# A change to a kernel

A Trainium2 kernel in raw Bass. Each change is traced through the code before it is run; then its result is given, and at the end why.

## The inputs

From the reference program:

~~~python
D_MODEL = 1024
BATCH = 1
SEQ = 256
DEPTH = 2
CHUNK = 64
N_MIXERS = 2
MLSTM_HEADS = 4
MLSTM_DK = 128
MLSTM_DV = 256
CONV_W = 4
POOL_WINDOWS = (2, 4, 8, 16)
POOL_GROUPS = 4
POOL_GW = D_MODEL // POOL_GROUPS
MEM_LEN = 256
XATTN_HEADS = 4
XATTN_HD = D_MODEL // XATTN_HEADS
D_FF = 4 * D_MODEL
N_A = (DEPTH + 1) // 2
N_B = DEPTH // 2
ALPHA = (2 * DEPTH) ** 0.25
BETA = (8 * DEPTH) ** -0.25
LN_EPS = 1e-5
DEPTH_2 = 1
N_DIFF_HEADS = 4
DIFF_HEAD_DIM = 64
DIFF_WIDTH = N_DIFF_HEADS * 2 * DIFF_HEAD_DIM
N_MLA_HEADS = 4
MLA_NOPE_DIM = 128
MLA_ROPE_DIM = 64
MLA_QK_DIM = MLA_NOPE_DIM + MLA_ROPE_DIM
MLA_V_DIM = 128
MLA_Q_RANK = 384
MLA_KV_RANK = 256
MLA_WIDTH = N_MLA_HEADS * MLA_V_DIM
MIX_WIDTH = DIFF_WIDTH + MLA_WIDTH
IN_WIDTH = 3 * DIFF_WIDTH + MLA_Q_RANK + MLA_KV_RANK + MLA_ROPE_DIM
IN_SPLITS = [DIFF_WIDTH, 2 * DIFF_WIDTH, 3 * DIFF_WIDTH,
             3 * DIFF_WIDTH + MLA_Q_RANK, 3 * DIFF_WIDTH + MLA_Q_RANK + MLA_KV_RANK]
N_MOD = 6
EPS = 1e-6
def setup_inputs(seed=0):
    out = dict(first_inputs(seed))
    for name, value in second_inputs(seed + 1).items():
        if name != "x":
            out[name + "_2"] = value
    return out
def setup_inputs(seed=0):
    import zlib
    import numpy as np
    out = dict(_drawn_inputs(seed))
    spreads = {}
    factors = {'mlstm_norm_g': 8.0,
     'pool_scale': 8.0,
     'mlp_b1': 6.071,
     'mlp_b2': 3.276,
     'lambda_q1_2': 3.104,
     'g_q_lat_2': 4.933}
    for name, (base, spread) in spreads.items():
        noise = np.random.default_rng([zlib.crc32(name.encode()), seed]).standard_normal(out[name].shape)
        drawn = base * np.exp(spread * noise) if base else spread * noise
        out[name] = __import__('jax').numpy.asarray(drawn.astype(out[name].dtype))
    for name, factor in factors.items():
        out[name] = (out[name] * factor).astype(out[name].dtype)
    return out
~~~

## The kernel

This version passes the check below. Parts that the changes do not touch are left out, as marked.

~~~python
import math
from contextlib import ExitStack
import numpy as np
import concourse.bass as bass
from concourse import mybir
F32 = mybir.dt.float32
F32R = mybir.dt.float32r
ACT = mybir.ActivationFunctionType
ALU = mybir.AluOpType
AX = mybir.AxisListType.X
ALPHA = 4 ** 0.25
LN_EPS = 1e-5
EPS = 1e-6
NEG = -1e30
NR = 4
NS = 4
CH = 2048
# ... lines 18 to 25 stand in the diff
        self.sem, self.at, self.n = sem, {}, 0
    def add(self, key):
        self.n += 1
        assert self.at.setdefault(key, self.n) == self.n, key
        return self.sem
    def __getitem__(self, key):
        assert key in self.at or not Count.known, key
        return self.sem, self.at.get(key, 1)
class Steps:
    def __init__(self, sem):
        self.sem, self.n = sem, 0
    def add(self):
        self.n += 1
        return self.sem
    def now(self):
        return self.sem, self.n
class Dry:
    def then_inc(self, sem, by=1):
        return self
# ... lines 45 to 50 left out
    def add(name, src, a, b):
        out.append((name, src, a, b))
# ... lines 53 to 56 left out
        for kh in range(2):
# ... lines 58 to 61 left out
        for kh in range(2):
# ... lines 63 to 108 left out
def qup_parts(w, raw):
    r = raw[:, 0:1152].rearrange("p (k h c) -> p k h c", k=3, h=2)
    o = w[:, 0:1536].rearrange("p (k c) -> p k c", k=3)
    part = lambda a: o[:, :, a:a + 128].rearrange("p k (h c) -> p k h c", h=2)
# ... lines 113 to 116 left out
def build_program(nc, I, out):
    ctx = ExitStack()
    with ctx:
        def sb(name, shape, dt=F32):
            return ctx.enter_context(nc.sbuf_tensor(name, shape, dt))
        def sem(name):
            return ctx.enter_context(nc.semaphore(name))
        counts = []
        def count(name):
            counts.append(Count(sem(name)))
            return counts[-1]
        RAW = [sb(f"raw{i}", [128, CH]) for i in range(NR)]
        WH = [sb(f"wh{i}", [128, CH], F32R) for i in range(NS)]
        WL = [sb(f"wl{i}", [128, CH], F32R) for i in range(NS)]
        X = sb("X", [128, 2, 1024])
        U = sb("U", [128, 2, 1024])
        S = sb("S", [128, 8, 256])
        XS = sb("XS", [128, 8, 512], F32R)
        XH, XL = XS[:, :, 0:256], XS[:, :, 256:512]
        KV = sb("KV", [128, 4096])
        FHT = sb("FHT", [128, 1280], F32R)
        FLT = sb("FLT", [128, 1280], F32R)
        AR = sb("AR", [128, 8800])
        FH = [FHT[:, 512 * i:512 * i + 512] for i in range(2)]
# ... lines 141 to 147 stand in the diff
        WB = [ctx.enter_context(nc.psum_tensor(f"WB{i}", [128, 512], F32)) for i in range(4)]
        sm_at = {}
        def cols(key, n):
            if key not in sm_at:
                a = max((b for _, b in sm_at.values()), default=0)
                sm_at[key] = (a, a + n)
                assert a + n <= 352
# ... lines 155 to 169 stand in the diff
        GH = FH[0][:, :].rearrange("p (k c) -> p k c", k=8)
        GL = FL[0][:, :].rearrange("p (k c) -> p k c", k=8)
        DT = [AR[:, 384 * n:384 * n + 384] for n in range(2)]
        SC = [AR[:, 768 + 384 * n:1152 + 384 * n] for n in range(2)]
        JK = AR[:, 1536:1792]
        UC = cols("uc", 72)
        MH = cols("mh", 2)
        CACT = cols("cact", 8)
# ... lines 178 to 185 left out
        WM = TMP[:, 1536:2624]
# ... lines 187 to 213 left out
        TR = BV[1][:, 256:384].rearrange("p (n t c) -> p n t c", n=2, t=2)
# ... lines 215 to 221 left out
        chunks = chunk_list(I)
        mms = [n for n, c in enumerate(chunks) if c[0][0] not in ("ada", "pool")]
        N = {c[0]: n for n, c in enumerate(chunks)}
        M = {chunks[n][0]: m for m, n in enumerate(mms)}
        s_raw = [sem(f"raw_in{i}") for i in range(NR)]
# ... lines 227 to 237 stand in the diff
            count("act_" + n) for n in "front mlstm y ln xa mlp pool mod mix ffn".split())
        dve_zero, dve_front, dve_mlstm, dve_y, dve_ln, dve_xa, dve_mlp, dve_mod, dve_mix, dve_ffn = (
            count("dve_" + n) for n in "zero front mlstm y ln xa mlp mod mix ffn".split())
        po_front, po_mlstm, po_ln, po_mod, po_mix = (
            count("po_" + n) for n in "front mlstm ln mod mix".split())
        act_own, dve_own, po_own = (sem(n + "_own") for n in ("act", "dve", "po"))
        def tensor(e):
            used, holder = [0], [None] * 4
            def bank(key):
                i = used[0] % 4
                used[0] += 1
                if holder[i] is not None:
                    e.wait_ge(*freed.get(holder[i], (dve_own, 1)))
                holder[i] = key
                bank_of[key] = WB[i]
                return WB[i]
            def fm(m, a, b, off, o, xh=XH, xl=XL, hi=None, lo=None):
                H, L = WH[m % NS], WL[m % NS]
                at = lambda k: slice(k * b + off, k * b + off + 128)
                e.wait_ge(*w_hi[m])
# ... lines 258 to 261 left out
                e.wait_ge(*w_lo[m])
# ... lines 263 to 269 left out
            def wide(m, key):
                H, L = WH[m % NS], WL[m % NS]
# ... lines 272 to 280 left out
            def tm(m, a, b, c0, c1, o, t, k0, start, stop, xh=XH, xl=XL, hi=None, lo=None, pick=None, amid=None):
                tk = slice(128 * t, 128 * t + 128)
                pick = pick or (lambda w, k: w[:, k * b + c0:k * b + c1])
                H, L = WH[m % NS], WL[m % NS]
# ... lines 285 to 320 left out
            def pair(s, names, cnt, free):
                ms = [M[n] for n in names]
                def part(n, t, w, x, ks, wait=None, start=False, stop=False):
                    for k in ks:
                        if wait:
                            wait(k)
                        f = e.matmul(YB[n][:, 256 * t:256 * t + 256], x[:, k, 128 * t:128 * t + 128],
                                     w[ms[n] % NS][:, 256 * k:256 * k + 256], start=start and k == 0,
                                     stop=stop and k == 7)
                    return f
                def first(n, t):
                    hi = ln_hi(s, t) if n == 0 else None
                    e.wait_ge(*w_hi[ms[n]])
                    part(n, t, WH, XH, range(4), hi, start=True)
                    e.wait_ge(*w_lo[ms[n]])
                    part(n, t, WL, XH, range(4))
                    part(n, t, WH, XH, range(4, 8), hi)
                    part(n, t, WL, XH, range(4, 8))
# ... lines 339 to 345 left out
                for n in range(2):
                    first(n, 1)
                    key = ("pair",) + names[n]
                    part(n, 1, WH, XL, range(8), ln_lo(s, 1) if n == 0 else None, stop=True).then_inc(cnt.add(key))
                    ends[ms[n]] = cnt[key]
            def turn_pair(key, src, ready, cnt):
                W = bank(key)
                e.wait_ge(*ready)
                for f in range(2):
                    for t in range(2):
                        p = e.transpose(W[:, 256 * f + 128 * t:256 * f + 128 * t + 128],
                                        src[:, 256 * t + 128 * f:256 * t + 128 * f + 128], IDN[:, :])
                p.then_inc(cnt.add(key))
            def turn(key, src, ks, cnt):
                W = bank(key)
# ... lines 361 to 393 stand in the diff
                        p = fm(m, 8, 256, 128 * f, W[:, 256 * f:256 * f + 256])
# ... lines 395 to 407 stand in the diff
                    e.wait_ge(*dve_front["gates"])
                    for k in range(8):
                        e.matmul(W[0:64, 0:256], GL[:, k, :], XH[:, k, :], start=False, stop=False)
                    for k in range(8):
                        p = e.matmul(W[0:64, 0:256], GH[:, k, :], XL[:, k, :], start=False, stop=k == 7)
                    p.then_inc(pe_front.add("gates"))
            def panel(name, j, cnt):
                Ws = [bank((name, j, t)) for t in range(2)]
                for kh in range(2):
                    m = M[name, j, kh]
                    for t in range(2):
                        p = tm(m, 4, 512, 0, 512, Ws[t][:, :], t, 4 * kh, kh == 0, kh == 1)
                        if kh == 1:
                            p.then_inc(cnt.add((name, j, t)))
                    if kh == 0:
                        p.then_inc(cnt.add((name, j, "half")))
                    ends[m] = cnt[(name, j, "half") if kh == 0 else (name, j, 1)]
            for j in range(4):
# ... lines 426 to 440 stand in the diff
            def mt_lo(k):
                if k % 2 == 0:
                    e.wait_ge(*dve_mlstm["mt", k // 2])
            def keys(j):
                m, W = M["mk", j], bank(("mk", j))
                for f in range(2):
                    p = fm(m, 8, 256, 128 * f, W[:, 256 * f:256 * f + 256],
                           hi=mt_hi if j == f == 0 else None, lo=mt_lo if j == f == 0 else None)
                p.then_inc(pe_mlstm.add(("mk", j)))
                ends[m] = pe_mlstm["mk", j]
            def head_a(h):
                W = bank(("mb", h))
                e.wait_ge(d_tab, 32)
                e.wait_ge(*dve_front["gm"])
# ... lines 455 to 457 left out
                e.wait_ge(*act_front["qc", 1])
# ... lines 459 to 461 left out
            def head_c(h):
                C = SC[h % 2]
                e.wait_ge(*dve_mlstm["sc", h])
                e.wait_ge(*act_front["vo", 1, 1])
# ... lines 466 to 510 left out
            def ln_hi(s, t, k0=0):
                def wait(k):
# ... lines 513 to 519 left out
            def ln_lo(s, t, k0=0):
                n = 4 if by_row(s) else 2
                def wait(k):
# ... lines 523 to 544 left out
                def turned(h):
                    W = bank(("xt", i, h))
                    P = halves(PB[h % 2])
                    e.wait_ge(*dve_xa["p", i, h])
                    for m in range(2):
                        for t in range(2):
                            p = e.transpose(W[:, 256 * m + 128 * t:256 * m + 128 * t + 128],
                                            P[:, t, 128 * m:128 * m + 128], IDN[:, :])
                    p.then_inc(pe_xa.add(("t", i, h)))
# ... lines 554 to 803 left out
            def xo(b):
                if b < 2:
                    hi = lambda t, k: e.wait_ge(*act_mix["xd", b])
                    lo = lambda t, k: e.wait_ge(*dve_mix["xd", b])
                else:
                    hi = lambda t, k: e.wait_ge(*act_mix["mo", 2 * b - 4 + k])
                    lo = lambda t, k: e.wait_ge(*dve_mix["mo", 2 * b - 4 + k])
# ... lines 811 to 833 left out
            def down(js):
                def free(t, nb):
                    return dve_mix["gated", 1, nb] if t else dve_ffn["u", 0] if nb else act_ffn["g", 0]
                rows("down", js[0], [("down", n) for n in js],
                     [(halves(FH[n % 2]), halves(FL[n % 2]), 0, lambda t, k, n=n: e.wait_ge(*act_ffn["h", n]),
# ... lines 839 to 851 left out
        def scalar(e):
            at, steps_ = [0], Steps(act_own)
            def hi_to(m):
                while at[0] < len(mms) and at[0] <= m:
                    k = at[0]
                    at[0] += 1
                    n = mms[k]
                    name, _, a, b = chunks[n]
                    raw, w = RAW[n % NR], WH[k % NS]
                    e.wait_ge(*landed(n))
                    if k >= NS:
                        e.wait_ge(*ends.get(k - NS, (act_own, 1)))
                    if name[0] == "qup":
                        for o, s in qup_parts(w, raw):
                            f = e.copy(o, s)
                    else:
                        f = e.copy(w[:, 0:a * b], raw[:, 0:a * b])
# ... lines 869 to 919 stand in the diff
                for t in range(2):
                    W = bank_of.get(("vo", j, t), WB[0])
                    e.wait_ge(*pe_front["vo", j, t])
# ... lines 923 to 926 left out
                    f.then_inc(act_front.add(("vo", j, t)))
                    freed["vo", j, t] = act_front["vo", j, t]
                if j == 0 or j == 2:
# ... lines 930 to 947 stand in the diff
                W = bank_of.get(("mk", j), WB[0])
                e.wait_ge(*pe_mlstm["mk", j])
                e.copy(KT[:, 2 * j:2 * j + 2, :], halves(W[:, :])).then_inc(act_mlstm.add(("mk", j)))
                freed["mk", j] = act_mlstm["mk", j]
            def head_a(h):
                D = DT[h % 2]
                if h == 0:
                    e.wait_ge(*dve_front["uc"])
# ... lines 956 to 965 left out
            def mem_values(j):
                hi_to(M["mv", j, 1] + 3)
                for t in range(2):
                    W = bank_of.get(("mv", j, t), WB[0])
                    e.wait_ge(*pe_mlstm["mv", j, t])
                    e.copy(VM[:, t, 512 * j:512 * j + 512], W[:, :]).then_inc(act_mlstm.add(("mv", j, t)))
# ... lines 972 to 983 left out
            def y_blocks(q):
                for t in range(2):
                    W = bank_of.get(("y", t, q), WB[0])
                    e.wait_ge(*pe_turn["y", t, q])
                    for n in range(4):
                        k = 4 * q + n
                        f = e.activation((XH[:, k] if q else YH[:, k])[:, 128 * t:128 * t + 128],
                                         W[:, 128 * n:128 * n + 128], ACT.Identity,
                                         scale=PC[:, C_NG + k:C_NG + k + 1])
# ... lines 993 to 1000 left out
            def norm(s, g, b, between, amid=None):
                for t in range(2):
                    tk = slice(128 * t, 128 * t + 128)
                    for q in range(4):
# ... lines 1005 to 1008 left out
                        for n, k in enumerate((2 * q, 2 * q + 1)):
                            f = e.activation(S[:, k, tk], W[:, 128 * n:128 * n + 128], ACT.Identity,
                                             bias=b(k), scale=g(k))
# ... lines 1012 to 1020 left out
            def ln(i, j, m):
# ... lines 1022 to 1030 left out
            def part(key, o, ready, cnt, done):
                e.wait_ge(*ready)
                for f in range(2):
                    p = e.copy(o[:, 256 * f:256 * f + 256], bank_of.get(key + (f,), WB[0])[:, 256:512])
                p.then_inc(cnt.add(done))
# ... lines 1036 to 1060 left out
                def turned(h):
                    W = bank_of.get(("xt", i, h), WB[0])
                    e.wait_ge(*pe_xa["t", i, h])
                    if h > 0:
                        e.wait_ge(*pe_xa["v", i, h - 1])
                    e.copy(PT, W[:, :]).then_inc(act_xa.add(("pt", i, h)))
                    freed["xt", i, h] = act_xa["pt", i, h]
# ... lines 1068 to 1322 left out
            for t in range(2):
# ... lines 1324 to 1326 left out
                cs = slice(512, 1024)
                e.wait_ge(*dve_ffn["out", t, 1])
                e.dma_start(out[0, 128 * t:128 * t + 128, cs], U[:, t, cs]).then_inc(d_out1, 16)
        def vector(e):
            at, steps_ = [0, 0], Steps(dve_own)
            def step(f):
                f.then_inc(steps_.add())
                e.wait_ge(*steps_.now())
            def lo_to(m):
                while at[0] < len(chunks) and at[1] <= m:
# ... lines 1337 to 1340 left out
                    if name[0] == "ada":
                        _, k, c = name
                        acc = MOD[:, 2048 * c:2048 * c + 2048]
                        e.wait_ge(*landed(n))
                        if k == 0 and c == 0:
                            e.wait_ge(*act_front["cact"])
                            e.wait_ge(d_mod, 16)
                        if k > 0:
                            e.wait_ge(*w_ada[N["ada", k - 1, c]])
                        e.scalar_tensor_tensor(acc, raw[:, :], CACT[:, k:k + 1], acc, ALU.mult, ALU.add
                                               ).then_inc(w_ada.add(n))
# ... lines 1352 to 1356 left out
                    H, L = WH[m_ % NS], WL[m_ % NS]
                    e.wait_ge(*w_hi[m_])
# ... lines 1359 to 1363 left out
                    f.then_inc(w_lo.add(m_))
            e.memset(GH.bitcast(F32), 0.0)
            e.memset(GL.bitcast(F32), 0.0).then_inc(dve_zero.add("gates"))
# ... lines 1367 to 1398 stand in the diff
                    step(e.tensor_scalar(QC[:, k, :], QP[:, k, 0:256], cw(0), None, ALU.mult))
                    for n in range(1, 4):
                        p = e.scalar_tensor_tensor(QC[:, k, :], QP[:, k, n:n + 256], cw(n), QC[:, k, :],
                                                   ALU.mult, ALU.add)
# ... lines 1403 to 1425 stand in the diff
            step(e.tensor_tensor_scan(G[1], G[3], G[2], 0.0, ALU.mult, ALU.add))
            e.wait_ge(*dve_zero["gt"])
            step(e.tensor_tensor(GT[0:4, :], G[0], G[1], ALU.subtract))
            e.tensor_tensor_scan(G[4], GT[0:4, :], GT[0:4, :], 0.0, ALU.max, ALU.max
# ... lines 1430 to 1438 stand in the diff
                    W = bank_of.get("uv", WB[0])
                    e.wait_ge(*pe_front["uv"])
                    e.tensor_copy(UC.rearrange("p (t c) -> p t c", t=2),
                                  W[:, 0:128].rearrange("p (t c) -> p t c", t=2)[:, :, 0:36]
                                  ).then_inc(dve_front.add("uc"))
# ... lines 1444 to 1456 stand in the diff
                    e.tensor_tensor(XL[:, 2 * q:2 * q + 2, :], S[:, 2 * q:2 * q + 2, :],
                                    XH[:, 2 * q:2 * q + 2, :].bitcast(F32), ALU.subtract
                                    ).then_inc(dve_mlstm.add(("mt", q)))
            def decays(h):
# ... lines 1461 to 1463 left out
                if h == 0:
                    e.wait_ge(d_tab, 32)
                    e.wait_ge(*act_front["qc", 1])
# ... lines 1467 to 1482 left out
            def head_c(h):
                for t in range(2):
                    Y, w = YB[(2 * h + t) % 4], cols(("hc", h, t), 4)
                    em = UC[:, 36 * t + 32 + h:36 * t + 33 + h]
# ... lines 1487 to 1526 left out
            def y_blocks(q):
                for t in range(2):
                    tk = slice(128 * t, 128 * t + 128)
                    W = bank_of.get(("y", t, q), WB[0])
                    e.wait_ge(*act_y["y", t, q])
                    for n in range(4):
                        k = 4 * q + n
                        H, L = (XH, XL) if q else (YH, YL)
# ... lines 1535 to 1544 left out
            def evac(s, t, q, g, b):
                tk = slice(128 * t, 128 * t + 128)
# ... lines 1547 to 1553 left out
                e.tensor_copy(XH[:, 2 * q:2 * q + 2, tk], S[:, 2 * q:2 * q + 2, tk]).then_inc(dve_ln.add(("hi", s, t, q)))
            def rms_low(s, t, q):
                tk = slice(128 * t, 128 * t + 128)
# ... lines 1557 to 1618 left out
                def first(self):
                    self.centre(0, 0)
                    self.centre(0, 1)
                    self.scale(0, 0)
                    self.scale(0, 1)
                def second(self):
                    self.head(1, 0)
                    self.head(1, 1)
                    self.centre(1, 0)
                    self.low(0, 0)
                    self.scale(1, 0)
                    self.low(0, 1)
                    self.centre(1, 1)
                    self.scale(1, 1)
                    self.low(1, 0)
                    self.low(1, 1)
# ... lines 1635 to 1738 left out
                e.tensor_copy(MC[:, :], bank_of.get("mod", WB[0])[:, 0:64].rearrange("p (n a) -> p n a", a=2)[:, :, 0]
                              ).then_inc(dve_mod.add("mcc"))
# ... lines 1741 to 1906 left out
            def gated(rows, cnt, n, t, h):
                cs = slice(512 * h, 512 * h + 512)
# ... lines 1909 to 1947 left out
            for t in range(2):
# ... lines 1949 to 1952 left out
                for h in range(2):
                    cs = slice(512 * h, 512 * h + 512)
                    e.scalar_tensor_tensor(U[:, t, cs], X[:, t, cs], cols(("rms", "out", t), 4)[:, 3:4], BV[gi][:, cs],
                                           ALU.mult, ALU.mult).then_inc(dve_ffn.add(("out", t, h)))
        def gpsimd(e):
            steps_, loads, users = Steps(po_own), [0], [None, None]
            def step(f):
                f.then_inc(steps_.add())
                e.wait_ge(*steps_.now())
            def bvec(name, src):
# ... lines 1963 to 1966 left out
                e.dma_start(BV[n][:, :], src.partition_broadcast(128)).then_inc(d_bv[n], 16)
                bv_of[name] = n, (d_bv[n], 16 * (loads[0] // 2 + (loads[0] % 2 if n == 0 else 0)))
                return bv_of[name]
# ... lines 1970 to 1996 stand in the diff
                    w = cols(("hc", h, t), 4)
                    e.wait_ge(*act_mlstm["sq", h, t])
                    step(e.tensor_scalar(w[:, 2:3], w[:, 2:3], 1 / 256, LN_EPS, ALU.mult, ALU.add))
# ... lines 2000 to 2022 left out
            e.dma_start(MOD[0:1, :], I["b_ada_2"][0].rearrange("(a c) -> a c", a=1)).then_inc(d_mod, 16)
            layer_norm(0, 0)
            layer_norm(0, 1)
            e.dma_start(WM, I["c_win"]).then_inc(d_wm, 16)
# ... lines 2027 to 2063 left out
        def sync(e):
            def load(n):
                if n >= NR:
                    before = chunks[n - NR][0]
                    e.wait_ge(*(w_ada[n - NR] if before[0] == "ada" else
                                pe_rows["pool", 1, 1] if before[0] == "pool" else w_lo[M[before]]))
                c = 0
                for src in parts(n):
                    size = math.prod(src.shape[1:])
                    dst = RAW[n % NR][:, c:c + size]
                    if len(src.shape) == 3:
# ... lines 2075 to 2087 stand in the diff
                    for dst, src in ((BV[0][:, :], I["c_alibi"]), (BV[1][:, 0:256], I["c_causal"]),
                                     (BV[1][:, 256:384], I["c_rope_t"]), (AR[:, 8192:8704], I["c_rope_f"])):
                        e.dma_start(dst, src).then_inc(d_tb, 16)
                    for k, x in enumerate(("q1", "q2", "k1", "k2")):
                        e.dma_start(LB[:, k, :], I[f"lambda_{x}_2"][0].partition_broadcast(128)).then_inc(d_lam, 16)
                load(n)
            for t in range(2):
                e.wait_ge(*dve_ffn["out", t, 0])
                e.dma_start(out[0, 128 * t:128 * t + 128, 0:512], U[:, t, 0:512]).then_inc(d_out0, 16)
            e.wait_ge(d_out0, 32)
            e.wait_ge(d_out1, 32)
# ... lines 2099 to 2104 left out
        Count.known = True
        block = ctx.enter_context(nc.Block())
        block.sync(sync)
        block.gpsimd(gpsimd)
# ... lines 2109 to 2114 stand in the diff
    c = {"c_idn": np.eye(128, dtype=f)}
    sel = np.zeros((4, 4, 128), f)
    for h in range(4):
        sel[h, h] = 1.0
    c["c_sel"] = sel.reshape(4, 512)
    c["c_msk"] = np.concatenate([np.where(p[None, :] >= p[:, None], 0.0, NEG), np.zeros((128, 128))], 1).astype(f)
    win = np.zeros((4, 256, 256), f)
    t = np.arange(256)
    for g, w in enumerate((2, 4, 8, 16)):
        inside = (t[None, :] >= t[:, None]) & (t[None, :] - t[:, None] < w)
        win[g] = inside / np.minimum(t + 1, w).astype(f)[None, :]
        win[g] -= np.eye(256, dtype=f)
    c["c_win"] = np.concatenate([np.concatenate([win[g, 0:128, 0:144], win[g, 128:256, 128:256]], 1)
                                 for g in range(4)], 1).astype(f)
    rel = (128 + p[:, None] - t[None, :]).astype(f)
    slopes = 2.0 ** (-8.0 * np.arange(1, 5, dtype=f) / 4)
    c["c_alibi"] = np.concatenate([np.where(rel >= 0, -s * rel, NEG) for s in slopes], 1).astype(f)
    c["c_causal"] = np.where(rel >= 0, 0.0, NEG).astype(f)
    inv = (f(10000.0) ** (-np.arange(0, 64, 2, dtype=f) / f(64))).astype(f)
    ang = (np.arange(256, dtype=f)[:, None] * inv[None, :]).astype(f)
    cos, sin = np.cos(ang).astype(f), np.sin(ang).astype(f)
# ... lines 2136 to 2152 stand in the diff
    build_program(nc, args, out)
    r = run_bass_kernel_spmd(nc, [arrays], core_ids=[0])
    return r.results[0]["out_0"]
~~~

## The check

Each version is built for the chip and then run in the instruction-level simulator with its race detector on. The run must end, and the outputs must be finite and agree with the reference within bounds. A version can fail by a data race, a semaphore race, a deadlock, NaN or inf, wrong values, a read of memory that it has not written, or a refusal by the build. The simulator fills memory that was never written with NaN and refuses most reads of bytes that still belong to an earlier tile. The race detector takes semaphore waits and drains, with what follows from them, as order. Queue order serves between TensorE's matmuls and transposes, except in the row-tile case below; on another engine it does not order a compute instruction's write after an earlier compute instruction's read, whatever the distance. It also counts as data races, when nothing orders them, two engines on one PSUM bank and 32-partition quadrant, reads included; two matmuls from different row tiles of one tiling mode into one bank and quadrant; and two Pool instructions in which different Q7 cores both read or both write the same 16 partitions, the cores being counted from each operand's start partition. A wait on an engine's compute instruction covers its earlier compute instructions. Most reads of SBUF or PSUM bytes last written under another tensor's name are refused, padding included.

## Change 1, to the kernel above

~~~diff
--- before.py
+++ after.py
@@ -18,8 +18,7 @@
 LAMBDA_INIT = 0.8 - 0.6 * math.exp(0.0)
 MIXER = ("k0 k2 y0 l0 v0 n0 a0 k1 z0 a1 b0 v1 q0 u0 c0 b1 e0 e1 c1 d0 k3 f0 d1 a2 g0 x0 q1 f1 r0 a3 b2 e2 "
          "c2 g1 b3 e3 f2 d2 c3 r1 f3 d3 g2 x1 g3").split()
-C_LNG, C_LNB, C_B1, C_NG, C_C = 32, 80, 128, 192, 200
-C_GM, C_GF, C_GQ, C_GK, C_GD = 256, 264, 272, 275, 277
+C_B1, C_NG, C_C, C_GM, C_GF, C_GQ, C_GK, C_GD, C_WG, C_GB = 32, 96, 104, 112, 120, 128, 131, 133, 134, 198
 class Count:
     known = False
     def __init__(self, sem):
@@ -141,7 +140,7 @@
         FL = [FLT[:, 512 * i:512 * i + 512] for i in range(2)]
         BV = [sb(f"bv{i}", [128, 1024]) for i in range(2)]
         IDN = sb("IDN", [128, 128])
-        PC = sb("PC", [128, 278])
+        PC = sb("PC", [128, 200])
         SM = sb("SM", [128, 352])
         BN = sb("BN", [128, 2, 16])
         YB = [ctx.enter_context(nc.psum_tensor(f"YB{i}", [128, 512], F32)) for i in range(4)]
@@ -155,15 +154,14 @@
             a, b = sm_at[key]
             return SM[:, a:b]
         halves = lambda w: w.rearrange("p (f c) -> p f c", f=2)
-        GRAW = BV[1][:, 768:832].rearrange("p (k c) -> p k c", k=8)
-        gb = cols("gb", 2)
+        GRAW = PC[:, C_WG:C_WG + 64].rearrange("p (k c) -> p k c", k=8)
+        gb = PC[:, C_GB:C_GB + 2]
         QP = AR[:, 0:8 * 260].rearrange("p (k c) -> p k c", k=8)
         QC = AR[:, 2080:2080 + 2048].rearrange("p (k c) -> p k c", k=8)
         V1 = AR[:, 4128:4128 + 2064].rearrange("p (t h c) -> p t h c", t=2, h=4)
         OG = AR[:, 6192:6192 + 2048].rearrange("p (t c) -> p t c", t=2)
         GT = AR[:, 8240:8240 + 256]
         MSK = AR[:, 8544:8800]
-        ROWS = QC.rearrange("p k c -> p (k c)")[:, 0:384].rearrange("p (r c) -> p r c", r=3)
         G = [BV[0][0:4, 256 * n:256 * n + 256] for n in range(4)] + [BV[1][0:4, 0:256]]
         CSEL = BV[1][0:4, 256:768]
         YH, YL = (w[:, 0:1024].rearrange("p (k c) -> p k c", k=4) for w in (FHT, FLT))
@@ -227,11 +225,13 @@
         parts = lambda n: chunks[n][1] if isinstance(chunks[n][1], list) else [chunks[n][1]]
         landed = lambda n: (s_raw[n % NR], 16 * sum(len(parts(i)) for i in range(n % NR, n + 1, NR)))
         ends, freed, bank_of, bv_of = {}, {}, {}, {}
-        d_idn, d_half, d_rows, d_gates, d_tab, d_mem, d_mod, d_wm, d_tb, d_lam, d_out0, d_out1 = (
-            sem("in_" + n) for n in "idn half rows gates tab mem mod wm tb lam out0 out1".split())
+        d_idn, d_cols, d_tab, d_mem, d_mod, d_wm, d_tb, d_lam, d_out0, d_out1 = (
+            sem("in_" + n) for n in "idn cols tab mem mod wm tb lam out0 out1".split())
+        d_xt = [sem(f"in_xt{q}") for q in range(4)]
+        d_first = [sem(f"in_first{q}") for q in range(3)] + [s_raw[0]]
         d_x = [sem(f"in_x{t}") for t in range(2)]
         d_bv = [sem(f"in_bv{n}") for n in range(2)]
-        w_hi, w_lo, w_half, w_ada, w_pool = (count(n) for n in "w_hi w_lo w_half w_ada w_pool".split())
+        w_hi, w_lo, w_first, w_ada, w_pool = (count(n) for n in "w_hi w_lo w_first w_ada w_pool".split())
         pe_turn, pe_front, pe_mlstm, pe_rows, pe_xa, pe_mlp, pe_pool, pe_mod, pe_mix, pe_ffn = (
             count("pe_" + n) for n in "turn front mlstm rows xa mlp pool mod mix ffn".split())
         act_front, act_mlstm, act_y, act_ln, act_xa, act_mlp, act_pool, act_mod, act_mix, act_ffn = (
@@ -361,33 +361,37 @@
                 for n, k in enumerate(ks):
                     f = e.transpose(W[:, 128 * n:128 * n + 128], src(k), IDN[:, :])
                 f.then_inc(cnt.add(key))
-            e.wait_ge(d_idn, 16)
-            for t in range(2):
-                e.wait_ge(d_x[t], 16)
-                for q in range(2):
-                    turn(("x", t, q), lambda k: X[:, t, 128 * k:128 * k + 128], range(4 * q, 4 * q + 4), pe_turn)
+            def blocks(Ws, m, w, x, ks, start=False, stop=False):
+                for f in range(2):
+                    for k in ks:
+                        p = e.matmul(Ws[f], w[m % NS][:, 256 * k + 128 * f:256 * k + 128 * f + 128], x[:, k, :],
+                                     start=start and k == 0, stop=stop and k == 7)
+                return p
             def first():
-                Ws = [bank(("in", 0, f))[:, 0:256] for f in range(2)]
-                def part(w, x, kh, start=False, stop=False):
-                    for f in range(2):
-                        for k in range(4 * kh, 4 * kh + 4):
-                            p = e.matmul(Ws[f], w[0][:, 256 * k + 128 * f:256 * k + 128 * f + 128], x[:, k, :],
-                                         start=start and k == 0, stop=stop and k == 7)
-                    return p
-                for kh in range(2):
-                    e.wait_ge(*act_front["x", 1, kh])
-                    e.wait_ge(*(w_half["hi"] if kh == 0 else w_hi[0]))
-                    part(WH, XH, kh, start=True)
-                    e.wait_ge(*(w_half["lo"] if kh == 0 else w_lo[0]))
-                    part(WL, XH, kh)
-                for kh in range(2):
-                    e.wait_ge(*dve_front["x", 1, kh])
-                    p = part(WH, XL, kh, stop=True)
-                return p
+                Ws = [YB[f][:, 0:256] for f in range(2)]
+                for q in range(4):
+                    ks = range(2 * q, 2 * q + 2)
+                    e.wait_ge(*act_front["x", q])
+                    e.wait_ge(*(w_first["hi", q] if q < 3 else w_hi[0]))
+                    blocks(Ws, 0, WH, XH, ks, start=True)
+                    e.wait_ge(*(w_first["lo", q] if q < 3 else w_lo[0]))
+                    blocks(Ws, 0, WL, XH, ks)
+                    if q > 0:
+                        e.wait_ge(*dve_front["x", q - 1])
+                        blocks(Ws, 0, WH, XL, range(2 * q - 2, 2 * q))
+                e.wait_ge(*dve_front["x", 3])
+                return blocks(Ws, 0, WH, XL, range(6, 8), stop=True)
+            def second():
+                m, Ws = M["in", 1], [bank(("in", 1, f))[:, 0:256] for f in range(2)]
+                e.wait_ge(*w_hi[m])
+                blocks(Ws, m, WH, XH, range(8), start=True)
+                blocks(Ws, m, WH, XL, range(8))
+                e.wait_ge(*w_lo[m])
+                return blocks(Ws, m, WL, XH, range(8), stop=True)
             for j in range(4):
                 m = M["in", j]
-                if j == 0:
-                    p = first()
+                if j < 2:
+                    p = (first, second)[j]()
                 else:
                     W = bank(("in", j))
                     for f in range(2):
@@ -395,13 +399,7 @@
                 p.then_inc(pe_front.add(("in", j)))
                 ends[m] = pe_front["in", j]
                 if j == 0:
-                    W = bank("cols")
-                    e.wait_ge(d_rows, 16 * 11)
-                    for r in range(3):
-                        p = e.transpose(W[:, 128 * r:128 * r + 128], ROWS[:, r, :], IDN[:, :])
-                    p.then_inc(pe_front.add("cols"))
-                if j == 1:
-                    W = bank("gates")
+                    W = YB[2]
                     e.wait_ge(*act_front["gates"])
                     for k in range(8):
                         e.matmul(W[0:64, 0:256], GH[:, k, :], XH[:, k, :], start=k == 0, stop=False)
@@ -426,15 +424,11 @@
                 panel("vo", j, pe_front)
                 if j == 0:
                     W = bank("uv")
+                    e.wait_ge(d_idn, 16)
                     e.wait_ge(*act_front["em"])
                     for t in range(2):
                         p = e.transpose(W[:, 64 * t:64 * t + 64], GT[0:64, 128 * t:128 * t + 128], IDN[0:64, 0:64])
                     p.then_inc(pe_front.add("uv"))
-                if j == 1 or j == 2:
-                    e.wait_ge(d_mem, 16)
-                    for q in range(2):
-                        turn(("mem", j - 1, q), lambda k: U[:, j - 1, 128 * k:128 * k + 128],
-                             range(4 * q, 4 * q + 4), pe_turn)
             def mt_hi(k):
                 if k % 2 == 0:
                     e.wait_ge(*act_mlstm["mt", k // 2])
@@ -869,51 +863,46 @@
                     f.then_inc(w_hi.add(k))
             def wait_own():
                 e.wait_ge(*steps_.now())
-            def blocks(key, q, t, n, cnt, wait, H=XH, L=XL):
-                e.wait_ge(*wait)
-                w = bank_of.get(key, WB[0])[:, 0:128 * n].rearrange("p (k c) -> p k c", k=n)
-                e.copy(H[:, 4 * q:4 * q + n, 128 * t:128 * t + 128], w).then_inc(cnt.add(key))
-            for t in range(2):
-                for q in range(2):
-                    blocks(("x", t, q), q, t, 4, act_front, pe_turn["x", t, q])
+            def projected(j):
+                e.wait_ge(*pe_front["in", j])
+                if j > 1:
+                    e.copy(QP[:, 2 * j:2 * j + 2, 3:259], halves(bank_of.get(("in", j), WB[0])[:, :])
+                           ).then_inc(act_front.add(("qp", j)))
+                    freed["in", j] = act_front["qp", j]
+                else:
+                    for f in range(2):
+                        W = bank_of.get(("in", 1, f), WB[0]) if j else YB[f]
+                        p = e.copy(QP[:, 2 * j + f, 3:259], W[:, 0:256])
+                    p.then_inc(act_front.add(("qp", j)))
+                    for f in range(2):
+                        freed["in", j, f] = act_front["qp", j]
+            for q in range(4):
+                ks, cs = slice(2 * q, 2 * q + 2), slice(512 * q, 512 * q + 512)
+                e.wait_ge(d_xt[q], 16)
+                e.copy(XH[:, ks, :], S[:, ks, :]).then_inc(act_front.add(("x", q)))
+                e.wait_ge(d_first[q], 16)
+                e.copy(WH[0][:, cs], RAW[0][:, cs]).then_inc(w_first.add(("hi", q)) if q < 3 else w_hi.add(0))
             at[0] = 1
-            e.wait_ge(*landed(0))
-            e.copy(WH[0][:, 1024:2048], RAW[0][:, 1024:2048]).then_inc(w_hi.add(0))
-            hi_to(M["in", 1])
-            e.wait_ge(d_gates, 48)
+            e.wait_ge(d_cols, 16)
             e.wait_ge(*dve_zero["gates"])
             e.copy(GH[:, :, 0:4], GRAW[:, :, 0:4])
             e.copy(GH[:, :, 32:36], GRAW[:, :, 4:8]).then_inc(act_front.add("gates"))
+            hi_to(M["in", 1])
+            projected(0)
             hi_to(M["in", 3])
-            for j in range(4):
-                if j == 2:
-                    e.wait_ge(*dve_front["abs"])
-                    e.activation(G[3], G[2], ACT.Exp, scale=-1.0).then_inc(steps_.add())
-                    wait_own()
-                    e.activation(G[4], G[3], ACT.Ln, bias=1.0).then_inc(act_front.add("ln"))
-                    hi_to(M["vo", 0, 1])
-                if j == 3:
-                    e.wait_ge(*dve_front["bM"])
-                    e.activation(GT[32:36, :], G[2], ACT.Exp, scale=-1.0).then_inc(act_front.add("em"))
-                    e.activation(CACT, PC[:, C_C:C_C + 8], ACT.Silu).then_inc(act_front.add("cact"))
-                e.wait_ge(*pe_front["in", j])
-                if j == 0:
-                    for f in range(2):
-                        p = e.copy(QP[:, f, 3:259], bank_of.get(("in", 0, f), WB[0])[:, 0:256])
-                    p.then_inc(act_front.add(("qp", 0)))
-                    for f in range(2):
-                        freed["in", 0, f] = act_front["qp", 0]
-                    W = bank_of.get("cols", WB[0])
-                    e.wait_ge(*pe_front["cols"])
-                    e.copy(PC[:, :], W[:, 0:278]).then_inc(act_front.add("pc"))
-                    freed["cols"] = act_front["pc"]
-                else:
-                    W = bank_of.get(("in", j), WB[0])
-                    e.copy(QP[:, 2 * j:2 * j + 2, 3:259], halves(W[:, :])).then_inc(act_front.add(("qp", j)))
-                    freed["in", j] = act_front["qp", j]
-                if j == 0:
-                    hi_to(M["vo", 0, 0])
-            hi_to(M["in", 3] + 3)
+            e.wait_ge(*dve_front["abs"])
+            e.activation(G[3], G[2], ACT.Exp, scale=-1.0).then_inc(steps_.add())
+            wait_own()
+            e.activation(G[4], G[3], ACT.Ln, bias=1.0).then_inc(act_front.add("ln"))
+            projected(1)
+            hi_to(M["vo", 0, 0])
+            e.wait_ge(*dve_front["bM"])
+            e.activation(GT[32:36, :], G[2], ACT.Exp, scale=-1.0).then_inc(act_front.add("em"))
+            e.activation(CACT, PC[:, C_C:C_C + 8], ACT.Silu).then_inc(act_front.add("cact"))
+            hi_to(M["vo", 0, 1])
+            projected(2)
+            hi_to(M["vo", 1, 0])
+            projected(3)
             e.wait_ge(*dve_zero["v1"])
             for j in range(4):
                 hi_to(M["vo", j, 1] + 3)
@@ -930,18 +919,9 @@
                     e.wait_ge(*dve_front["conv", j // 2 * 2 + 1])
                     e.activation(QC[:, 2 * j:2 * j + 4, :], QC[:, 2 * j:2 * j + 4, :], ACT.Silu
                                  ).then_inc(act_front.add(("qc", j // 2)))
-                if j == 1 or j == 2:
-                    t = j - 1
-                    e.wait_ge(*pe_turn["mem", t, 0])
-                    W = bank_of.get(("mem", t, 0), WB[0])
-                    e.copy(S[:, 0:4, 128 * t:128 * t + 128], W[:, :].rearrange("p (k c) -> p k c", k=4)
-                           ).then_inc(act_front.add(("mem", t)))
-                    freed["mem", t, 0] = act_front["mem", t]
             e.wait_ge(*pe_front["vo", 3, 1])
-            e.wait_ge(*act_front["mem", 1])
+            e.wait_ge(d_mem, 16)
             for q in range(4):
-                if q == 2:
-                    e.wait_ge(*dve_front["mem", 1])
                 e.copy(XH[:, 2 * q:2 * q + 2, :], S[:, 2 * q:2 * q + 2, :]).then_inc(act_mlstm.add(("mt", q)))
             def keys(j):
                 hi_to(M["mk", j] + 3)
@@ -1367,32 +1347,19 @@
             e.memset(QP[:, :, 0:3], 0.0).then_inc(dve_zero.add("qp"))
             e.memset(V1[:, :, :, 256:258], 1.0).then_inc(dve_zero.add("v1"))
             e.memset(GT[0:64, :], 0.0).then_inc(dve_zero.add("gt"))
-            def x_low(t, q):
-                W = bank_of.get(("x", t, q), WB[0])
-                tk = slice(128 * t, 128 * t + 128)
-                e.wait_ge(*act_front["x", t, q])
-                e.tensor_tensor(XL[:, 4 * q:4 * q + 4, tk], W[:, :].rearrange("p (k c) -> p k c", k=4),
-                                XH[:, 4 * q:4 * q + 4, tk].bitcast(F32), ALU.subtract
-                                ).then_inc(dve_front.add(("x", t, q)))
-                freed["x", t, q] = dve_front["x", t, q]
-            x_low(0, 0)
-            x_low(0, 1)
-            e.wait_ge(d_half, 16)
-            e.tensor_copy(WH[0][:, 0:1024], RAW[0][:, 0:1024]).then_inc(w_half.add("hi"))
-            e.wait_ge(*w_half["hi"])
-            e.tensor_tensor(WL[0][:, 0:1024], RAW[0][:, 0:1024], WH[0][:, 0:1024].bitcast(F32), ALU.subtract
-                            ).then_inc(w_half.add("lo"))
-            x_low(1, 0)
+            for q in range(4):
+                ks, cs = slice(2 * q, 2 * q + 2), slice(512 * q, 512 * q + 512)
+                e.wait_ge(*(w_first["hi", q] if q < 3 else w_hi[0]))
+                e.tensor_tensor(WL[0][:, cs], RAW[0][:, cs], WH[0][:, cs].bitcast(F32), ALU.subtract
+                                ).then_inc(w_first.add(("lo", q)) if q < 3 else w_lo.add(0))
+                e.wait_ge(*act_front["x", q])
+                e.tensor_tensor(XL[:, ks, :], S[:, ks, :], XH[:, ks, :].bitcast(F32), ALU.subtract
+                                ).then_inc(dve_front.add(("x", q)))
             at[:] = [1, 1]
-            e.wait_ge(*w_hi[0])
-            e.tensor_tensor(WL[0][:, 1024:2048], RAW[0][:, 1024:2048], WH[0][:, 1024:2048].bitcast(F32), ALU.subtract
-                            ).then_inc(w_lo.add(0))
-            x_low(1, 1)
             def conv(j):
                 e.wait_ge(*act_front["qp", j])
                 e.wait_ge(*dve_zero["qp"])
-                if j == 0:
-                    e.wait_ge(*act_front["pc"])
+                e.wait_ge(d_cols, 16)
                 for f in range(2):
                     k = 2 * j + f
                     cw = lambda n: PC[:, 8 * n + k:8 * n + k + 1]
@@ -1403,23 +1370,20 @@
                         if n < 3:
                             step(p)
                     p.then_inc(dve_front.add(("conv", j) if f else ("conv0", j)))
-            lo_to(M["in", 1])
             e.wait_ge(*act_front["gates"])
             for o, c in ((0, 0), (32, 4)):
                 p = e.tensor_tensor(GL[:, :, o:o + 4], GRAW[:, :, c:c + 4], GH[:, :, o:o + 4].bitcast(F32),
                                     ALU.subtract)
             p.then_inc(dve_front.add("gates"))
-            lo_to(M["in", 3])
-            conv(0)
-            W = bank_of.get("gates", WB[0])
+            lo_to(M["in", 1])
             e.wait_ge(*pe_front["gates"])
-            e.tensor_scalar(G[0], W[0:4, 0:256], gb[0:4, 0:1], None, ALU.add)
-            e.tensor_copy(G[1], W[32:36, 0:256]).then_inc(dve_front.add("g1"))
-            freed["gates"] = dve_front["g1"]
-            e.wait_ge(*dve_front["g1"])
+            e.tensor_scalar(G[0], YB[2][0:4, 0:256], gb[0:4, 0:1], None, ALU.add)
+            step(e.tensor_copy(G[1], YB[2][32:36, 0:256]))
             step(e.tensor_scalar(G[1], G[1], gb[0:4, 1:2], None, ALU.add))
             e.scalar_tensor_tensor(G[2], G[1], -1.0, G[1], ALU.mult, ALU.max).then_inc(dve_front.add("abs"))
-            lo_to(M["vo", 0, 0])
+            lo_to(M["in", 2])
+            conv(0)
+            lo_to(M["in", 3])
             e.wait_ge(*act_front["ln"])
             e.scalar_tensor_tensor(G[2], G[1], 0.0, G[4], ALU.min, ALU.subtract)
             step(e.memset(G[3], 1.0))
@@ -1430,9 +1394,9 @@
                                  ).then_inc(dve_front.add("gm"))
             e.wait_ge(*dve_front["gm"])
             e.tensor_tensor(G[2], G[1], G[4], ALU.add).then_inc(dve_front.add("bM"))
-            lo_to(M["vo", 0, 1])
+            lo_to(M["vo", 0, 0])
             conv(1)
-            lo_to(M["in", 3] + 3)
+            lo_to(M["vo", 1, 0])
             for j in range(4):
                 lo_to(M["vo", j, 1] + 3)
                 if j == 0:
@@ -1444,13 +1408,6 @@
                     freed["uv"] = dve_front["uc"]
                 if j < 2:
                     conv(2 + j)
-                if j == 1 or j == 2:
-                    t = j - 1
-                    e.wait_ge(*pe_turn["mem", t, 1])
-                    W = bank_of.get(("mem", t, 1), WB[0])
-                    e.tensor_copy(S[:, 4:8, 128 * t:128 * t + 128], W[:, :].rearrange("p (k c) -> p k c", k=4)
-                                  ).then_inc(dve_front.add(("mem", t)))
-                    freed["mem", t, 1] = dve_front["mem", t]
             def mem_lows():
                 for q in range(4):
                     e.wait_ge(*act_mlstm["mt", q])
@@ -1970,27 +1927,12 @@
             def rsqrt(o, x, sem_):
                 e.tensor_tensor(o, x, MH[:, 0:o.shape[1]], ALU.pow).then_inc(sem_)
             e.memset(MH, -0.5).then_inc(po_front.add("mh"))
-            e.memset(ROWS[:, 1:3, :], 0.0).then_inc(po_front.add("rows"))
-            vec = lambda v: v.rearrange("(k c) -> k c", c=128)
-            mat = lambda v: v.rearrange("i (k c) -> (i k) c", c=128)
-            lnr = lambda v: v.rearrange("i j (k c) -> (i j k) c", c=128)
-            e.dma_start(GRAW, I["mlstm_w_in"][0][:, 3072:3080].rearrange("(k p) c -> p k c", p=128)
-                        ).then_inc(d_gates, 16)
-            e.wait_ge(*po_front["rows"])
-            for dst, src in ((ROWS[0:32, 0, :], mat(I["mlstm_conv_w"][0])), (ROWS[32:80, 0, :], lnr(I["ln_g"])),
-                             (ROWS[80:128, 0, :], lnr(I["ln_b"])), (ROWS[0:64, 1, :], mat(I["mlp_b1"])),
-                             (ROWS[64:72, 1, :], vec(I["mlstm_norm_g"][0])), (ROWS[72:80, 1, :], vec(I["c_2"][0])),
-                             (ROWS[0:8, 2, :], vec(I["g_mix_2"][0])), (ROWS[8:16, 2, :], vec(I["g_ffn_2"][0])),
-                             (ROWS[16:19, 2, :], vec(I["g_q_lat_2"][0])), (ROWS[19:21, 2, :], vec(I["g_kv_lat_2"][0])),
-                             (ROWS[21:22, 2, :], vec(I["g_diff_out_2"][0]))):
-                e.dma_start(dst, src).then_inc(d_rows, 16)
-            for n in range(2):
-                e.dma_start(gb[0:4, n:n + 1], I["mlstm_gate_b"][0, 4 * n:4 * n + 4].rearrange("(p a) -> p a", a=1)
-                            ).then_inc(d_gates, 16)
+            e.wait_ge(*act_front["x", 3])
+            e.wait_ge(*dve_front["x", 3])
             e.dma_start(CSEL, I["c_sel"]).then_inc(d_tab, 16)
             e.dma_start(MSK[:, :], I["c_msk"]).then_inc(d_tab, 16)
-            e.wait_ge(*pe_front["in", 0])
-            e.dma_start(U[:, :, :], I["mem"][0].rearrange("(t p) c -> p t c", p=128)).then_inc(d_mem, 16)
+            e.wait_ge(*pe_front["in", 3])
+            e.dma_start(S[:, :, :], I["mem_t"]).then_inc(d_mem, 16)
             e.wait_ge(*po_front["mh"])
             for h in range(4):
                 for t in range(2):
@@ -2075,13 +2017,18 @@
                         dst = dst.rearrange("p (a b) -> p a b", a=src.shape[1])
                     e.dma_start(dst, src).then_inc(s_raw[n % NR], 16)
                     c += size
-            e.dma_start(IDN[:, :], I["c_idn"]).then_inc(d_idn, 16)
-            for t in range(2):
-                e.dma_start(X[:, t, :], I["x"][0, 128 * t:128 * t + 128, :]).then_inc(d_x[t], 16)
-            for kh, done in enumerate((d_half, s_raw[0])):
-                dst = RAW[0][:, 1024 * kh:1024 * kh + 1024].rearrange("p (a b) -> p a b", a=4)
-                e.dma_start(dst, chunks[0][1][:, 4 * kh:4 * kh + 4, :]).then_inc(done, 16)
+            for q in range(4):
+                ks, dst = slice(2 * q, 2 * q + 2), RAW[0][:, 512 * q:512 * q + 512]
+                e.dma_start(S[:, ks, :], I["x_t"][:, ks, :]).then_inc(d_xt[q], 16)
+                e.dma_start(dst.rearrange("p (a b) -> p a b", a=2), chunks[0][1][:, ks, :]).then_inc(d_first[q], 16)
+                if q == 2:
+                    e.dma_start(PC[:, :], I["cols"]).then_inc(d_cols, 16)
             for n in range(1, len(chunks)):
+                if n == 4:
+                    e.dma_start(IDN[:, :], I["c_idn"]).then_inc(d_idn, 16)
+                if n == 8:
+                    for t in range(2):
+                        e.dma_start(X[:, t, :], I["x"][0, 128 * t:128 * t + 128, :]).then_inc(d_x[t], 16)
                 if n == N["dv", 1]:
                     e.wait_ge(*pe_mod["g", 1, 1])
                     e.wait_ge(*dve_ln["x", "12", 1, 1])
@@ -2109,6 +2056,16 @@
         block.scalar(scalar)
         block.vector(vector)
         block.tensor(tensor)
+def laid_out(I):
+    turned = lambda a: a.reshape(256, 8, 128).transpose(2, 1, 0)
+    vec = lambda a: a.reshape(-1, 128).T
+    gate_b = np.zeros((128, 2), np.float32)
+    gate_b[0:4] = I["mlstm_gate_b"][0].reshape(2, 4).T
+    gates = I["mlstm_w_in"][0][:, 3072:3080].reshape(8, 128, 8).transpose(1, 0, 2).reshape(128, 64)
+    names = ["mlp_b1", "mlstm_norm_g", "c_2", "g_mix_2", "g_ffn_2", "g_q_lat_2", "g_kv_lat_2", "g_diff_out_2"]
+    columns = [vec(I["mlstm_conv_w"][0])] + [vec(I[n]) for n in names] + [gates, gate_b]
+    out = {"x_t": turned(I["x"][0]), "mem_t": turned(I["mem"][0]), "cols": np.concatenate(columns, 1)}
+    return {k: np.ascontiguousarray(v) for k, v in out.items()}
 def constants():
     f = np.float32
     p = np.arange(128)
@@ -2136,17 +2093,17 @@
     c["c_rope_t"] = np.concatenate([x[128 * t:128 * t + 128] for x in (cos, sin) for t in range(2)], 1)
     c["c_rope_f"] = np.concatenate([np.tile(cos.T, (4, 1)), np.tile(np.concatenate([-sin.T, sin.T]), (2, 1))], 1)
     return {k: np.ascontiguousarray(v, dtype=f) for k, v in c.items()}
-_INS = ["x", "mem", "mlstm_w_in", "mlstm_gate_b", "mlstm_conv_w", "mlstm_norm_g", "mlstm_w_out", "pool_w",
-        "pool_scale", "mem_w_kv", "xattn_wq", "xattn_wo", "mlp_w1", "mlp_b1", "mlp_w2", "mlp_b2", "ln_g", "ln_b",
-        "c_2", "w_ada_2", "b_ada_2", "g_mix_2", "w_in_2", "lambda_q1_2", "lambda_k1_2", "lambda_q2_2",
-        "lambda_k2_2", "g_diff_out_2", "g_q_lat_2", "w_q_up_2", "g_kv_lat_2", "w_kv_up_2", "w_out_2", "g_ffn_2",
-        "w_ffn_gate_2", "w_ffn_up_2", "w_ffn_down_2", "g_final_2"]
+_INS = ["x", "mlstm_w_in", "mlstm_w_out", "pool_w", "pool_scale", "mem_w_kv", "xattn_wq", "xattn_wo", "mlp_w1",
+        "mlp_w2", "mlp_b2", "ln_g", "ln_b", "w_ada_2", "b_ada_2", "w_in_2", "lambda_q1_2", "lambda_k1_2",
+        "lambda_q2_2", "lambda_k2_2", "w_q_up_2", "w_kv_up_2", "w_out_2", "w_ffn_gate_2", "w_ffn_up_2",
+        "w_ffn_down_2", "g_final_2"]
 def kernel(**inputs):
     import concourse.bacc as bacc
     from concourse.bass_utils import run_bass_kernel_spmd
     nc = bacc.Bacc("TRN2", target_bir_lowering=False, num_devices=1)
     arrays, args = {}, {}
-    for name, a in [(n, np.ascontiguousarray(inputs[n])) for n in _INS] + list(constants().items()):
+    laid = {n: np.ascontiguousarray(inputs[n]) for n in _INS} | laid_out(inputs)
+    for name, a in list(laid.items()) + list(constants().items()):
         arrays[f"in_{name}"] = a
         args[name] = nc.dram_tensor(f"in_{name}", a.shape, mybir.dt.from_np(a.dtype), kind="ExternalInput").ap()
     out = nc.dram_tensor("out_0", (1, 256, 1024), F32, kind="ExternalOutput").ap()
~~~

### Trace

1. Hunks in order.
- Column constants: C_LNG and C_LNB go, the rest are renumbered; PC shrinks from 278 to 200 columns.
- GRAW and `gb` become views of PC; ROWS goes.
- Semaphores: `d_half`, `d_rows`, `d_gates` go; `d_cols`, `d_xt[4]`, `d_first` (three new plus `s_raw[0]`) arrive; Count `w_half` becomes `w_first`.
- Tensor: the x transposes go; `first` runs in quarters on YB[0..1], `second` takes two WB banks, the column transposes go, gates move to YB[2], the `d_idn` wait moves to "uv", the mem transposes go.
- Scalar: quarter copies of XH and WH[0], `projected(j)`, reordered front; mem evacuation is replaced by a `d_mem` wait.
- Vector: quarter lows into WL[0] and XL, reordered gates and conv, mem copies removed.
- Pool: row loads go, two waits are added, mem goes straight into S.
- Sync: quarter loads, PC load, IDN at n == 4, X at n == 8.
- Host: `laid_out`, a shorter `_INS`.

2. Do the PC columns agree with the constants? conv_w gives 32, so C_B1 = 32; mlp_b1 is 64, so 96; norm 8 gives 104; c 8 gives 112; mix 8 gives 120; ffn 8 gives 128; q 3 gives 131; kv 2 gives 133; diff 1 gives 134; gates 64 gives 198; gate_b 2 gives 200. All match C_NG through C_GB and the width. Any use of C_LNG would be in left-out lines and cannot be judged here.

3. Does the host layout match the tiles? `a.reshape(256, 8, 128).transpose(2, 1, 0)` gives [128, 8, 256], the shape of S, with feature 128k+p at partition p. GRAW needs [p, k, c], and `reshape(8, 128, 8).transpose(1, 0, 2)` gives that. `gate_b[0:4]` receives a (2, 4) array transposed, so column 0 is the first four biases, as `gb[0:4, 0:1]` expects. This matches.

4. PSUM banks. YB[0], YB[1] and YB[2] hold "in" 0 and the gates. The evacuating reads are ACT's `projected(0)` and DVE's `e.tensor_scalar(G[0], YB[2][0:4, 0:256], ...)` and `e.tensor_copy(G[1], YB[2][32:36, 0:256])`. Later YB use in head_c comes after PE waits on `act_front["qc", 1]` and `dve_mlstm["sc", h]`, both later on those engines' queues than the reads. The WB rotation is now in-1 on WB0 and WB1, in-2 on WB2, in-3 on WB3, then vo(0,0) on WB0, gated by `freed["in", 1, 0]`, which is "qp" 1. That holds.

5. S reuse. Pool's mem load waits `pe_front["in", 3]`. Are the front's readers of S finished by then? XH copies were on ACT and XL subtractions on DVE; Pool has already waited `act_front["x", 3]` and `dve_front["x", 3]`, which cover the earlier quarters. Closed by those two lines.

6. The quarter handshake. ACT does `e.copy(WH[0][:, cs], RAW[0][:, cs]).then_inc(w_first.add(("hi", q)) if q < 3 else w_hi.add(0))`. DVE does `.then_inc(w_first.add(("lo", q)) if q < 3 else w_lo.add(0))`. How many engines increment the one semaphore of `w_first`? Two. In the replaced code both `w_half` increments sat on DVE, so program order made their numbers meaningful.

7. Numbers. `Count.add` assigns `self.n` in tracing order. The order of the dry pass is in left-out lines; with scalar traced before vector, as the printed blocks are listed, hi 0, 1, 2 become 1, 2, 3 and lo 0, 1, 2 become 4, 5, 6. If vector came first, lo would be 1 to 3 and hi 0 would be 4, a value DVE would await before its first increment with only three ACT increments available: a hang. Scalar first is the natural reading.

8. Trip by trip on DVE. q = 0: `e.wait_ge(*(w_first["hi", q] ...))` is ≥ 1. Only hi 0 can be the first increment, since lo 0 follows this wait. Good. DVE then runs lo 0 and increments; the value is now 2 if hi 1 has not happened. q = 1: the wait is ≥ 2. It can be met by hi 0 plus hi 1, or by hi 0 plus DVE's own lo 0. Does anything order hi 1 before lo 0? ACT's hi 1 follows `d_xt[1]`, the copy of XH quarter 1 and `d_first[1]`; DVE waits on none of those before lo 0. Nothing orders them.

9. The same trip continued. When the wait is met by lo 0, DVE reads `RAW[0][:, 512:1024]` and `WH[0][:, 512:1024]` without knowing that ACT has written WH. The only wait between is `act_front["x", 0]`, which comes before hi 0's own copy on ACT. The chip's engines run independent streams joined only by semaphores, as the Trainium skill's architecture page states, so queue position on ACT gives DVE nothing. The early path is also the likely one: ACT must wait for two more DMAs and run two copies, while DVE runs lo 0 and one XL subtraction.

10. PE suffers likewise. At q = 0 it waits lo 0 as ≥ 4, out of six increments from two engines: hi 0-2 with lo 0, or hi 0, hi 1 with lo 0, lo 1, can both make 4. At q = 1 hi is ≥ 2, met by hi 0 and lo 0. PE's ≥ 2 follows its ≥ 4, though, and four increments imply at least one hi and one lo only. At q = 2, DVE's wait is ≥ 3, which hi 0, lo 0 and lo 1 can meet with hi 1 and hi 2 still open. At q = 3 the separate `w_hi[0]` is clean, having one incrementing engine.

11. Other shared semaphores, briefly. `d_first[3]` is `s_raw[0]` at 16, and `landed(4)` counts on from one part of chunk 0, so the slot arithmetic agrees. `d_xt` and `d_first` have one DMA each. `d_tab` receives two DMAs and is awaited at the full 32. `act_front` and `dve_front` each have one engine.

12. Liveness of the reordered front. ACT needs "abs" after hi_to in-3; DVE reaches "abs" after `lo_to(M["in", 1])` and the PE gates, which need only in-0, GH and GL. DVE's `conv(0)` needs "qp" 0, which ACT does before waiting on "abs". `conv(1)` needs "qp" 1, which ACT does before "bM". No cycle appears.

13. Weighing. The column packing, host layout, S reuse and bank rotation close. The fault is that `w_first` is incremented by ACT and DVE with no mutual order, so DVE's ≥ 2 wait can be met by its own lo 0. The structural ambiguity exists on every schedule; the resulting unordered read of WH[0] (a data race, or a read of unwritten bytes) lies behind that wait and is met second. The forecast is a semaphore race at the first quarters of chunk 0, with the data race or unwritten read as the next possibilities.

Verdict before the run: it fails with a semaphore race (chance of passing: 4 in 100).

### Result

The version failed with a data race.

~~~text
RaceCondition: Single-core race (core 0)
READ(raw0) without proper synchronization with prior op WRITE(raw0) that updates in_first1 to 16, but this READ only waited on in_first1 >= 0. The prior op is SDMA packets on HWDGE queue of SP (qSPDynamicHW) engines 0,1,2,3,4,5,6,7,8,9,10,11,12,13,14,15 (#3 on engine 0).
Prior Instruction I-55 :  SP DMACopy out=[dt.float32@raw0_set+512:[[2048, 128], [256, 2], [1, 256]]] in=[dt.float32@in_mlstm_w_in_set+788480:[[3080, 128], [394240, 2], [1, 256]]] queue=qSPDynamicHW mode=Copy oob_is_err=True cce_op=AluOpType.bypass single_packet=False ant_dge_precooked=True  update:S[in_first1]+=16
Current Instruction I-2092 : DVE TensorTensor wait:S[w_first]>=2 out=[dt.float32r@wl0_set+512:[[2048, 128], [1, 512]]] in=[dt.float32@raw0_set+512:[[2048, 128], [1, 512]], dt.float32@wh0_set+512:[[2048, 128], [1, 512]]] op=AluOpType.subtract  update:S[w_first]++1
~~~

## Trying a fix

Steps 8 and 9 found it: I-2092 reads raw0 quarter 1 behind `w_first` >= 2, which hi 0 plus lo 0 meet, so I-55's raising `in_first1` to 16 is never inherited. Lows need their own semaphore, leaving `w_first` to ACT; the other printed waits on lows follow.

~~~diff
--- before.py
+++ after.py
@@ -232,5 +232,6 @@
         d_x = [sem(f"in_x{t}") for t in range(2)]
         d_bv = [sem(f"in_bv{n}") for n in range(2)]
-        w_hi, w_lo, w_first, w_ada, w_pool = (count(n) for n in "w_hi w_lo w_first w_ada w_pool".split())
+        w_hi, w_lo, w_first, w_flow, w_ada, w_pool = (
+            count(n) for n in "w_hi w_lo w_first w_flow w_ada w_pool".split())
         pe_turn, pe_front, pe_mlstm, pe_rows, pe_xa, pe_mlp, pe_pool, pe_mod, pe_mix, pe_ffn = (
             count("pe_" + n) for n in "turn front mlstm rows xa mlp pool mod mix ffn".split())
@@ -375,5 +376,5 @@
                     e.wait_ge(*(w_first["hi", q] if q < 3 else w_hi[0]))
                     blocks(Ws, 0, WH, XH, ks, start=True)
-                    e.wait_ge(*(w_first["lo", q] if q < 3 else w_lo[0]))
+                    e.wait_ge(*(w_flow["lo", q] if q < 3 else w_lo[0]))
                     blocks(Ws, 0, WL, XH, ks)
                     if q > 0:
@@ -1352,5 +1353,5 @@
                 e.wait_ge(*(w_first["hi", q] if q < 3 else w_hi[0]))
                 e.tensor_tensor(WL[0][:, cs], RAW[0][:, cs], WH[0][:, cs].bitcast(F32), ALU.subtract
-                                ).then_inc(w_first.add(("lo", q)) if q < 3 else w_lo.add(0))
+                                ).then_inc(w_flow.add(("lo", q)) if q < 3 else w_lo.add(0))
                 e.wait_ge(*act_front["x", q])
                 e.tensor_tensor(XL[:, ks, :], S[:, ks, :], XH[:, ks, :].bitcast(F32), ALU.subtract
~~~

Each Count now has one incrementing engine: `w_first` reaches 2 only after ACT's hi 1, which waited `d_first[1]`, so DVE inherits both RAW[0] and WH[0]. PE's waits on highs and lows become exact. One semaphore more should fit. The main risk is a hidden second fault: the change dropped PE's printed waits on `d_x`, and whether left-out readers of X wait on it cannot be seen. A pass is still more likely. Chance of passing: 72 in 100.

The patched version passed the check.

The run confirms that separate counts for highs and lows satisfy the check and that nothing behind them fails there; the patched version was not run on a chip. It cures the fault and keeps the quarter-by-quarter overlap, at one semaphore more. Even with hi 1 before lo 0, the wait did not guarantee the order. The forecast's doubt about `d_x` rested on left-out lines. "Each Count" is also wider than the printed lines show: they settle it for `w_first` and `w_flow`, while the increments of `w_pool`, for one, are left out.

## Why change 1 failed

The rule: a count proves an event only if every set of increments that can meet it contains that event's own increment or one ordered after the event. It follows from the code, and the failing run shows the result. The replaced code put both `w_half` increments on DVE, whose own order fixed the numbers. A chip could be harmed too: the Trainium skill's architecture page says that engines run in parallel and synchronise only through semaphores, so stale bytes could be read (not run).

The trace in hindsight. Steps 6 to 9 reach the cause, and the printed wait of 2 confirms step 7's numbering. The wrong step is 13: the unordered read "lies behind that wait and is met second". It assumed that the ambiguous wait would be reported before the access behind it, and tested nothing for that. Steps 8 and 9 had already traced the broken order to a concrete access, and the check counts such an access as a data race, so that outcome was available. Step 13 also names only WH[0] and drops the RAW[0] read, the one reported.

Step 10's list for PE's wait of 4 is incomplete: hi 0 with lo 0, lo 1 and lo 2 also makes 4, since DVE can pass its waits for 2 and 3 on hi 0 and its own increments. The patched version has none of these mixed counts.

To carry over. When a change lets a second engine increment a counted semaphore, list every set of increments that meets each wait, then follow the weakest set to the first access it leaves unordered; that access may be reported as a data race.
